# A change to a kernel

A Trainium2 kernel in raw Bass for eight cores. Each change is traced through the code before it is run; then its result is given, and at the end why.

## The inputs

From the reference program:

~~~python
D_MODEL = 1024
BATCH = 8
SEQ = 2048
DEPTH = 1
DEC_BATCH = 128
DEC_SEQ = 8
D_CONF = D_MODEL
CONF_K = 31
D_RNN = 5 * D_MODEL // 4
RNN_BLOCKS = 8
RNN_BLK = D_RNN // RNN_BLOCKS
RNN_K = 4
LRU_C = 8.0
D_FF = 3 * D_MODEL
FFN_K = 3
N_MOD = 6
EPS = 1e-6
IN_SPLITS = [D_CONF, 2 * D_CONF, 2 * D_CONF + D_RNN, 2 * D_CONF + 2 * D_RNN, 2 * D_CONF + 2 * D_RNN + D_MODEL]
D_IN = 2 * D_CONF + 2 * D_RNN + 2 * D_MODEL
def setup_inputs(seed: int = 0) -> dict:
    key = jax.random.key(seed)
    ks = jax.random.split(key, 40)
    f32 = jnp.float32
    nrm = lambda k, shape, scale: jax.random.normal(k, shape, f32) * scale
    L = DEPTH
    u_a = jax.random.uniform(ks[0], (L, D_RNN), f32, 0.9, 0.999)
    s = u_a ** (1.0 / LRU_C)
    lru_lambda = jnp.log(s / (1.0 - s))
    return {
        "x_prompt": nrm(ks[1], (BATCH, SEQ, D_MODEL), 1.0),
        "x_sample": nrm(ks[2], (DEC_BATCH, DEC_SEQ, D_MODEL), 1.0),
        "state_conf_conv": nrm(ks[3], (L, DEC_BATCH, CONF_K - 1, D_CONF), 0.5),
        "state_rnn_conv": nrm(ks[4], (L, DEC_BATCH, RNN_K - 1, D_RNN), 0.5),
        "state_rnn_h": nrm(ks[5], (L, DEC_BATCH, D_RNN), 0.5),
        "state_ffn_conv": nrm(ks[6], (L, DEC_BATCH, FFN_K - 1, 2 * D_FF), 0.5),
        "c_prompt": nrm(ks[7], (BATCH, D_MODEL), 1.0),
        "c_sample": nrm(ks[8], (DEC_BATCH, D_MODEL), 1.0),
        "w_ada": nrm(ks[9], (L, D_MODEL, N_MOD * D_MODEL), 0.5 * D_MODEL ** -0.5),
        "b_ada": nrm(ks[10], (L, N_MOD * D_MODEL), 0.02),
        "g_norm1": 1.0 + nrm(ks[11], (L, D_MODEL), 0.02),
        "w_in": nrm(ks[12], (L, D_MODEL, D_IN), D_MODEL ** -0.5),
        "w_conf_dw": nrm(ks[13], (L, CONF_K, D_CONF), CONF_K ** -0.5),
        "b_conf_dw": nrm(ks[14], (L, D_CONF), 0.02),
        "g_conf_ln": 1.0 + nrm(ks[15], (L, D_CONF), 0.02),
        "b_conf_ln": nrm(ks[16], (L, D_CONF), 0.02),
        "w_conf_out": nrm(ks[17], (L, D_CONF, D_MODEL), D_CONF ** -0.5),
        "w_rnn_conv": nrm(ks[18], (L, RNN_K, D_RNN), RNN_K ** -0.5),
        "b_rnn_conv": nrm(ks[19], (L, D_RNN), 0.02),
        "w_rg": nrm(ks[20], (L, RNN_BLOCKS, RNN_BLK, RNN_BLK), RNN_BLK ** -0.5),
        "b_rg": nrm(ks[21], (L, D_RNN), 0.02),
        "w_ig": nrm(ks[22], (L, RNN_BLOCKS, RNN_BLK, RNN_BLK), RNN_BLK ** -0.5),
        "b_ig": nrm(ks[23], (L, D_RNN), 0.02),
        "lru_lambda": lru_lambda,
        "w_rnn_out": nrm(ks[24], (L, D_RNN, D_MODEL), D_RNN ** -0.5),
        "w_out": nrm(ks[25], (L, D_MODEL, D_MODEL), D_MODEL ** -0.5),
        "g_norm2": 1.0 + nrm(ks[26], (L, D_MODEL), 0.02),
        "w_up": nrm(ks[27], (L, D_MODEL, 2 * D_FF), D_MODEL ** -0.5),
        "w_ffn_dw": nrm(ks[28], (L, FFN_K, 2 * D_FF), FFN_K ** -0.5),
        "b_ffn_dw": nrm(ks[29], (L, 2 * D_FF), 0.02),
        "w_down": nrm(ks[30], (L, D_FF, D_MODEL), D_FF ** -0.5),
        "g_final": 1.0 + nrm(ks[31], (D_MODEL,), 0.02),
    }
~~~

## The kernel

This version passes the check below. Parts that the changes do not touch are left out, as marked.

~~~python
import contextlib
import numpy as np
import concourse.bass as bass
import concourse.mybir as mybir
from concourse.bass_utils import run_bass_kernel_spmd
F32 = mybir.dt.float32
BF16 = mybir.dt.bfloat16
AF = mybir.ActivationFunctionType
ALU = mybir.AluOpType
NCORES = 8
D = 1024
T = 2048
NS = 16
TS = 8
DR = 1280
DFF = 3072
NPASS = 2
EPS = 1e-6
KC = 31
PVO = {}
_o = 0
for _n, _w in [("g1", 8), ("g2", 8), ("gf", 8), ("bcd", 8), ("gln", 8), ("bln", 8),
# ... lines 23 to 26 left out
NPV = _o
STO = {}
# ... lines 29 to 33 left out
NST = _o
def gate_klist():
    out = []
    for j in range(10):
        lo, hi = 128 * j, 128 * j + 127
        g_lo, g_hi = lo // 160, hi // 160
        k_lo, k_hi = (160 * g_lo) // 128, (160 * g_hi + 159) // 128
        out.append(list(range(k_lo, k_hi + 1)))
    return out
KLIST = gate_klist()
PW = (896, 1152)
W = (1024, 1152)
CBASE = (0, 1024)
NCMAX = 1152
class Tile:
    def __init__(self, t, c0, cn, ns):
        self.t, self.c0, self.cn, self.ns = t, c0, cn, ns
        self.pn = cn - ns
    def of(self, buf, ch):
        return buf[:, ch, self.c0:self.c0 + self.cn]
NB = (4 + 112 + NS * 5, 4 + 144)
NV = (128, 144)
NW = (192, 144)
LTILES = ((0, 512), (512, 512)), ((0, 432), (432, 432), (864, 288))
TILES = ([Tile(0, 0, 512, 0), Tile(1, 512, 512, 128)], [Tile(t, 384 * t, 384, 0) for t in range(3)])
def by_phase(ap, n):
    return ap.rearrange("p (q n) -> p n q", n=n)
def by_sample(ap):
    return ap.rearrange("p (s t) -> p s t", t=TS)
class Counts:
    def __init__(self, known=None):
        self.known = known
        self.n = {}
        self.at_ = {}
        self.sems = {}
    def up(self, sem, *key):
        self.n[sem] = self.n.get(sem, 0) + 1
        self.at_[key] = (sem, self.n[sem])
        return 1
    def landed(self, sem, *key):
        self.n[sem] = self.n.get(sem, 0) + 16
        self.at_[key] = (sem, self.n[sem])
        return 16
    def also(self, key, *other):
        self.at_[other] = self.at_[key]
    def at(self, *key):
        if self.known is None:
            return self.sems["none"], 0
        sem, v = self.known[key]
        return self.sems[sem], v
class Gate:
    def __init__(self, e):
        self.e = e
        self.met = {}
    def wait_ge(self, sem, v):
        if v > self.met.get(sem.name, 0):
            self.met[sem.name] = v
            self.e.wait_ge(sem, v)
class Step:
    def __init__(self, kind, p, i=0, t=0):
        self.kind, self.p, self.i, self.t = kind, p, i, t
        self.w, self.ps, self.tb, self.stt = [], {}, {}, []
NWB, PF = 11, 9
NRX = 7
GD = 8
class Plan:
    def __init__(self):
        self.steps = []
        self.slabs = []
        self.slab_of = {}
        self.last_use = {}
        self.npsum = 0
        self.ngt = 0
        self.nft = 0
        self.nht = 0
        self.nst = 0
        self.sq_user = None
        self.rstd = {}
        self.lnstt = {}
        self.bias_bank = self.npsum
        self.npsum += 1
        for t in range(2):
            self.step("xn", 0, 0, t)
        self.sq(0, 1, 0)
        self.stat(0, 1, 0)
        for k in range(4):
            self.ada(8 + k)
            self.ada(k)
            self.nrm(0, 1, 0, k)
        self.sq(0, 1, 1)
        self.stat(0, 1, 1)
        for k in range(4):
            self.nrm(0, 1, 1, k)
        for k in range(4, 8):
            self.ada(8 + k)
            self.ada(k)
            for t in range(2):
                self.nrm(0, 1, t, k)
        self.nrms(0, 1)
        self.step("states", 0)
        self.step("conf in", 0)
        for p in range(NPASS):
            self.mix(p)
            self.ffn(p)
    def step(self, kind, p, i=0, t=0):
        s = Step(kind, p, i, t)
        self.steps.append(s)
        return s
    def slab(self, s, key, kc=8):
        if key not in self.slab_of:
            self.slab_of[key] = len(self.slabs)
            self.slabs.append((key[1:], kc))
        s.w.append(self.slab_of[key])
        self.last_use[self.slab_of[key]] = s
    def bank(self, s, key, n=1):
        s.ps[key] = self.npsum
        self.npsum += n
    def gt(self, s, key=0):
        s.tb[key] = self.ngt
        self.ngt += 1
    def ft(self, s, key=0):
        s.tb[key] = self.nft
        self.nft += 1
    def ht(self, s):
        s.tb[0] = self.nht
        self.nht += 1
    def sq(self, p, w, t):
        s = self.step("sq", p, w, t)
        s.before = self.sq_user
        self.sq_user = ("stat", p, w, t)
    def stat(self, p, w, t):
        s = self.step("stat", p, w, t)
        self.bank(s, 0)
        s.stt = [self.nst]
        self.nst += 1
        self.rstd[p, w, t] = s.stt[0]
    def ada(self, fc):
        s = self.step("ada", 0, fc)
        self.slab(s, (0, "w_ada", fc))
        self.bank(s, 0)
    def nrm(self, p, w, t, ch):
        s = self.step("nrm", p, ch, t)
        s.which = w
        s.stt = [self.rstd[p, w, t]]
        self.gt(s)
    def nrms(self, p, w):
        s = self.step("nrms", p, 0, 1)
        s.which = w
        s.stt = [self.rstd[p, w, 1]]
    def fin(self, p, t):
        for ch in range(8):
            self.step("fin", p, ch, t).stt = [self.rstd[p, 3, t]]
        self.step("store", p, 0, t)
    def proj(self, kind, p, i, key, kc=8):
        s = self.step(kind, p, i)
        self.slab(s, (p,) + key, kc)
        self.bank(s, 0, len(TILES[p]))
        return s
    def rx(self, p, j):
        s = self.proj("rx", p, j, ("w_in", 16 + j))
        self.ht(s)
        self.step("conv4", p, j).tb = s.tb
    def glu(self, p, ch):
        s = self.step("glu", p, ch)
        for n, key in (("g", 8 + ch), ("v", ch)):
            self.slab(s, (p, "w_in", key))
            self.bank(s, n, len(TILES[p]))
        self.ht(s)
    def mx(self, p, ch):
        for half in range(2):
            self.step("mx", p, ch, half)
    def conv(self, p, ch):
        for half in range(2):
            self.bank(self.step("conv", p, ch, half), 0, 2)
    def bounce(self, p, u, v):
        s = self.step("bounce", p)
        s.u, s.v = u, v
    def mga(self, p, f):
        self.proj("mga", p, f, ("w_in", 36 + f))
    def rnn(self, p, j):
        self.proj("rg", p, j, ("w_in", 26 + j))
        s = self.step("gates", p, j)
        for n, w in (("r", "w_rg"), ("i", "w_ig")):
            self.slab(s, (p, w, j), 3)
            self.bank(s, n, len(TILES[p]))
        self.step("sqrt", p, j)
    def lnsq(self, p, t):
        s = self.step("lnsq", p, 0, t)
        s.before = self.sq_user
        self.sq_user = ("ln stat", p, t)
    def lnstat(self, p, t):
        s = self.step("lnstat", p, 0, t)
        self.bank(s, "s")
        self.bank(s, "q")
        s.stt = [self.nst, self.nst + 1]
        self.nst += 2
        self.lnstt[p, t] = s.stt
    def ln(self, p, t):
        for ch in range(8):
            s = self.step("ln", p, ch, t)
            s.stt = self.lnstt[p, t]
            self.gt(s)
    def mix(self, p):
        nt = len(TILES[p])
        self.nht = 0
        left = list(range(16, 40)) if p == 0 else []
        def adas(n):
            for _ in range(n):
                if left:
                    self.ada(left.pop(0))
        for j in range(NRX):
            self.rx(p, j)
            if p > 0 and j < len(TILES[p - 1]):
                self.stat(p - 1, 3, j)
                if j + 1 < len(TILES[p - 1]):
                    self.sq(p - 1, 3, j + 1)
                self.fin(p - 1, j)
            if j in (2, 4):
                ch = j // 2 - 1
                self.step("halo", p, ch)
                self.glu(p, ch)
                self.bounce(p, ch, None)
        self.mx(p, 0)
        for j in range(9):
            if j < 2:
                for ch in range(2 + 3 * j, 5 + 3 * j):
                    self.step("halo", p, ch)
            self.rnn(p, j)
            if j < 8:
                self.conv(p, j)
            if j < 7:
                self.mx(p, j + 1)
            self.step("scan", p, j)
            if j < 6:
                self.glu(p, j + 2)
            if j < 8:
                self.bounce(p, j + 2 if j < 6 else None, j)
            if 1 <= j <= 3:
                self.rx(p, j + 6)
            if j > 5:
                self.mga(p, j - 2)
            adas(3)
        self.lnsq(p, 0)
        self.rnn(p, 9)
        self.mga(p, 7)
        self.lnstat(p, 0)
        self.step("scan", p, 9)
        self.lnsq(p, 1)
        self.mga(p, 0)
        self.lnstat(p, 1)
        self.ln(p, 0)
        self.mga(p, 1)
        if nt == 3:
            self.lnsq(p, 2)
            self.lnstat(p, 2)
        self.ln(p, 1)
        self.mga(p, 2)
        self.mga(p, 3)
        if nt == 3:
            self.ln(p, 2)
        self.step("xload", p)
        for f in range(8):
            self.proj("co", p, f, ("w_co", f))
            s = self.step("yb", p, f)
            self.slab(s, (p, "w_ro", f, 0), 5)
            self.slab(s, (p, "w_ro", f, 1), 5)
            self.slab(s, (p, "w_in", 44 + f))
            self.bank(s, "m", nt)
            self.bank(s, "y", nt)
            for t in range(nt):
                self.gt(s, t)
        for t in range(nt):
            for f in range(8):
                s = self.step("out", p, f, t)
                self.slab(s, (p, "w_out", f))
                self.bank(s, 0)
                if f == 1 and t > 0:
                    self.stat(p, 2, t - 1)
                if f >= 2 and t > 0:
                    self.nrm(p, 2, t - 1, f - 2)
            if t > 0:
                for ch in (6, 7):
                    self.nrm(p, 2, t - 1, ch)
            self.sq(p, 2, t)
    def up(self, p, n, v, t=None):
        s = self.step("up", p, 24 * v + n, t)
        self.slab(s, (p, "w_up", 24 * v + n))
        self.bank(s, 0, len(TILES[p]) if t is None else 1)
        if not t:
            self.ft(s)
            self.first[24 * v + n] = s.tb
        s.tb = self.first[24 * v + n]
        s.sl = 2 * (n % 2) + v
    def taps(self, p, n, v):
        s = self.step("taps", p, 24 * v + n)
        s.tb = self.first[24 * v + n]
        s.sl = 2 * (n % 2) + v
    def mul(self, p, n):
        s = self.step("mul", p, n)
        s.tb = {"g": self.first[n][0], "v": self.first[24 + n][0]}
    def down(self, p, q, f, t=None):
        s = self.step("down", p, f, t)
        s.q = q
        self.slab(s, (p, "w_dn", q, f))
        self.bank(s, 0, len(TILES[p]) if t is None else 1)
    def ffn(self, p):
        nt = len(TILES[p])
        self.nft = 0
        self.first = {}
        for t in range(nt):
            for n in (0, 1):
                for v in (0, 1):
                    self.up(p, n, v, t)
            if t == 0:
                self.stat(p, 2, nt - 1)
                if p == 0:
                    self.nrms(p, 2)
                for ch in range(8):
                    self.nrm(p, 2, nt - 1, ch)
        self.taps(p, 0, 0)
        self.taps(p, 0, 1)
        self.taps(p, 1, 0)
        self.mul(p, 0)
        self.taps(p, 1, 1)
        left = list(range(40, 48)) if p == 0 else []
        for n in range(2, 24):
            self.up(p, n, 0)
            self.taps(p, n, 0)
            self.mul(p, n - 1)
            self.up(p, n, 1)
            self.taps(p, n, 1)
            if left:
                self.ada(left.pop(0))
            if n >= 9:
                self.down(p, (n - 9) // 8, (n - 9) % 8)
            if p + 1 < NPASS and n == 17:
                self.step("xn", p + 1, 0, 0)
            if p + 1 < NPASS and n == 22:
                self.sq(p + 1, 1, 0)
            if p + 1 < NPASS and n == 23:
                self.stat(p + 1, 1, 0)
        self.mul(p, 23)
        self.down(p, 1, 7)
        if p + 1 < NPASS:
# ... lines 378 to 380 left out
            for ch in range(8):
                self.nrm(p + 1, 1, 0, ch)
            for f in range(8):
                self.down(p, 2, f)
                if f >= 4 and f - 3 < nn:
                    self.sq(p + 1, 1, f - 3)
                if f >= 5 and f - 4 < nn:
                    self.stat(p + 1, 1, f - 4)
                    for ch in range(8):
                        self.nrm(p + 1, 1, f - 4, ch)
            self.sq(p, 3, 0)
        else:
            for t in range(nt):
                for f in range(8):
                    self.down(p, 2, f, t)
                    if f == 1 and t > 0:
                        self.stat(p, 3, t - 1)
                        self.fin(p, t - 1)
# ... lines 399 to 402 left out
    def __init__(self, ps, c0, cn, t, sh, s=False):
        self.ps, self.c0, self.cn, self.t, self.sh, self.s = ps, c0, cn, t, sh, s
    def of(self, buf):
        return self.sh(buf[:, self.c0:self.c0 + self.cn])
def build_program(nc, dram, known):
    plan = Plan()
    C = Counts(known)
    top = [16640]
    def alloc(name, shape, dt, at=None):
        nb = int(np.prod(shape[1:])) * (4 if dt == F32 else 2)
        nb = (nb + 63) // 64 * 64
        if at is None:
            at = top[0]
            top[0] += nb
        assert at + nb <= 229376, (name, at + nb)
        ends[name] = at + nb
        return nc.alloc_sbuf_tensor_at(name, list(shape), dt, offset=at).ap()
    ends = {}
    PV = alloc("PV", [128, NPV], F32)
    CNEG = alloc("CNEG", [128, 20], F32)
    HB = alloc("HB", [128, 20], F32)
    HBA = alloc("HBA", [128, 8], F32)
    MSKF = alloc("MSKF", [128, 128], F32)
    CTs = alloc("CTs", [128, 8, 17], F32)
    MSK = alloc("MSK", [128, 128], BF16)
    BH = alloc("BH", [128, 16], BF16)
    BD = alloc("BD", [128, 8], F32)
    BM = alloc("BM", [128, 1], F32)
    ONES = alloc("ONES", [128, 128], BF16)
    CTb = alloc("CTb", [128, 8, 17], BF16)
    MOD = alloc("MOD", [128, 48, 17], F32)
    ST = alloc("ST", [128, NST], F32)
    CSN = alloc("CSN", [128, 8, NS * TS], BF16)
    UH = alloc("UH", [128, 8, 32], BF16)
    WT = alloc("WT", [128, 64, 40], BF16)
    RXH = alloc("RXH", [128, 10, 3], BF16)
    UPH = alloc("UPH", [128, 48, 2], BF16)
    HCAR = alloc("HCAR", [128, 10], F32)
    FX = alloc("FX", [128, 16], F32)
    FG = alloc("FG", [128, NS * TS], F32)
    EPSB = alloc("EPSB", [128, 1], F32)
    H = alloc("H", [128, 8, NCMAX], BF16)
    WB = alloc("WB", [128, NWB, 8 * 128], BF16)
    vat = top[0]
    STAT = [alloc("STAT%d" % i, [128, 512], F32) for i in range(4)]
    V8 = [alloc("V8%d" % i, [128, 8, 144], BF16, at=vat + 2304 * i) for i in range(3)]
    gat = top[0]
    GT = [alloc("GT%d" % i, [128, 512], F32) for i in range(4)]
    uat = top[0]
    SQ = alloc("SQ", [128, 8, 512], BF16)
    xat = top[0]
    X = alloc("X", [128, 8, NCMAX], F32)
    yat = top[0]
    YA = alloc("YA", [128, 8, NCMAX], BF16)
    rat = top[0]
    top[0] = xat
    BT = [[alloc("B%s%d" % (n, i), [128, NCMAX], F32) for n in ("R", "I", "A")] for i in range(2)]
    MX = [alloc("MX0", [128, 20, 128], BF16), alloc("MX1", [128, 20, 128], BF16, at=gat)]
# ... lines 461 to 463 left out
    FT = [alloc("FT%d" % i, [128, NCMAX], F32) for i in range(4)]
    top[0] = rat
    UC = alloc("UC", [128, 8, 8 * NB[0]], BF16)
    RX = alloc("RX", [128, NRX, 3 + PW[1]], BF16)
    hat = top[0]
    HG = alloc("HG", [128, 10, NCMAX], BF16)
    CSB = alloc("CSB", [128, 8, NS * 32], BF16, at=hat + 6 * 2 * NCMAX)
    top[0] = rat
    GV = alloc("GV", [128, 24, NCMAX], BF16)
    UPB = alloc("UPB", [128, 4, 2 + PW[1]], BF16)
    FS = alloc("FS", [128, 8, NS * TS], F32, at=rat + 20 * 2 * NCMAX)
    XN = [[alloc("XN00", [128, 8, 512], F32, at=yat), alloc("XN01", [128, 8, 512], F32, at=rat)],
          [alloc("XN10", [128, 8, 384], F32, at=rat), alloc("XN11", [128, 8, 384], F32, at=rat + 12288),
           alloc("XN12", [128, 8, 384], F32, at=yat)]]
    PS = nc.alloc_psum_tensor("psb", [128, 8 * 512], F32).ap()
    def pv(name, i, w=1):
        o = PVO[name] + i
        return PV[:, o:o + w]
    def st(name):
        o, w = STO[name]
        return ST[:, o:o + w]
    def ps1(n, cn):
        return PS[:, (n % 8) * 512:(n % 8) * 512 + cn]
# ... lines 487 to 505 left out
    def cut(p, part):
        if p > 0 or part.c0 + part.cn <= PW[0]:
            return [part]
        n = PW[0] - part.c0
        return [Part(part.ps[:, 0:n], part.c0, n, part.t, same),
                Part(by_sample(part.ps[:, n:n + NS * TS]), PW[0], NS * TS, part.t, by_sample, True)]
    def parts(p, n0):
        return [c for r in runs(p, n0) for c in cut(p, r)]
    def flat(p):
        a = [Part(None, 0, PW[p], len(TILES[p]) - 1, same)]
        if p == 0:
            a.append(Part(None, PW[0], NS * TS, 1, by_sample, True))
        return a
    def one(p, t, n):
        tl = TILES[p][t]
        return Part(ps1(n, tl.cn), tl.c0, tl.cn, t, same)
    def windows(buf2, h, part, j):
        if part.s:
            o = h + PW[0]
            return buf2[:, o:o + NS * (h + TS)].rearrange("p (s w) -> p s w", w=h + TS)[:, :, j:j + TS]
        return part.sh(buf2[:, part.c0 + j:part.c0 + j + part.cn])
    def hist_s(buf2, h, j, n):
        o = h + PW[0]
        return buf2[:, o:o + NS * (h + TS)].rearrange("p (s w) -> p s w", w=h + TS)[:, :, j:j + n]
    def old(p, ch):
        return UC[:, ch, 0:8 * NB[p]].rearrange("p (q n) -> p q n", n=NB[p])[:, :, 0:4]
    def final(p, ch):
        n = PW[p] // 8
        return UC[:, ch, 0:8 * NB[p]].rearrange("p (q n) -> p q n", n=NB[p])[:, :, n:n + 4]
    def samples(ch):
        return UC[:, ch, 0:8 * NB[0]].rearrange("p (q n) -> p q n", n=NB[0])[:, :, 116:196].rearrange("p q (s w) -> p q s w", w=5)
    def mod_s(sec, ch):
        return MOD[:, sec * 8 + ch, 0:16].unsqueeze(2).to_broadcast([128, NS, TS])
    def mod_p(sec, ch):
        return MOD[:, sec * 8 + ch, 16:17]
    def wsrc(m):
        key, kc = plan.slabs[m]
        return dram[key[0]][key[1]] if len(key) == 2 else dram[key[0]][key[1], key[2]]
    def wb(m):
        return WB[:, m % NWB, :].rearrange("p (k f) -> p k f", f=128)
    SEMS = ["none", "consts", "fs_in", "rs_in", "h_in", "cs_in", "wt_in", "cs_old", "cs_new", "st_out", "x_in", "xn_in0", "xn_in1", "xn_in2",
# ... lines 547 to 553 left out
    def pe_program(e):
        g = Gate(e)
        def bank(n):
            if n >= 8:
                g.wait_ge(*C.at("bank free", n - 8))
        def proj(s, sem, name, unit, ks, rhs, ready, ts=None):
            p = s.p
            n = unit
            for tl in (TILES[p] if ts is None else ts):
                bank(n)
                for x, (m, k) in enumerate(ks):
                    g.wait_ge(*C.at("slab in", m))
                    ready(x, tl)
                    mm = e.matmul(ps1(n, tl.cn), lhsT=wb(m)[:, k, :], rhs=rhs(x, tl), start=x == 0, stop=x == len(ks) - 1)
                mm.then_inc(C.sems[sem], C.up(sem, name, p, s.i, tl.t))
                n += 1
            for m, k in ks:
                if plan.last_use[m] is s:
                    C.also((name, p, s.i, tl.t), "slab", m)
        def k8(m):
            return [(m, k) for k in range(8)]
        def h_ready(p, which):
            def ready(k, tl):
                g.wait_ge(*C.at("H", p, which, k, tl.t))
                if tl.ns:
                    g.wait_ge(*C.at("H s", p, which))
            return ready
# ... lines 581 to 587 left out
        for s in plan.steps:
# ... lines 589 to 597 left out
            elif kind == "ada":
# ... lines 599 to 606 left out
                C.also(("ada", i), "slab", m)
            elif kind == "rx":
                proj(s, "pe_rnn", "rx", s.ps[0], k8(s.w[0]), h_of, h_ready(p, 1))
            elif kind == "rg":
                proj(s, "pe_rnn", "rg", s.ps[0], k8(s.w[0]), h_of, h_ready(p, 1))
            elif kind == "gates":
                kl = KLIST[i]
                for m, n in zip(s.w, ("r", "i")):
                    proj(s, "pe_rnn", "gate " + n, s.ps[n], [(m, k) for k in range(len(kl))],
                         lambda x, tl: tl.of(RX, kl[x] % NRX),
                         lambda x, tl: g.wait_ge(*C.at("xr", p, kl[x])))
            elif kind == "glu":
                proj(s, "pe_conf", "glu g", s.ps["g"], k8(s.w[0]), h_of, h_ready(p, 1))
                proj(s, "pe_conf", "glu v", s.ps["v"], k8(s.w[1]), h_of, h_ready(p, 1))
            elif kind == "conv":
                h = s.t
# ... lines 623 to 662 left out
    def act_program(e):
        g = Gate(e)
        def ft(p, n):
            if n >= 4:
                g.wait_ge(*C.at("FT read", p, n - 4))
            return FT[n % 4]
        def ht(p, n):
            if n >= 2:
                g.wait_ge(*C.at("HT read", p, n - 2))
            return FT[n % 2]
        def free(s, key, p, name, t=None):
            for x in range(len(TILES[p]) if t is None else 1):
                C.also(name, "bank free", s.ps[key] + x)
# ... lines 676 to 683 left out
        for s in plan.steps:
            p, i, kind = s.p, s.i, s.kind
            if kind == "sq":
# ... lines 687 to 689 left out
                for ch in range(8):
                    if i == 1:
                        g.wait_ge(*C.at("XN", p, s.t))
                        src = XN[p][s.t][:, ch, :]
                    else:
                        g.wait_ge(*C.at("X" if i == 2 else "X3", p, ch, s.t))
                        src = tl.of(X, ch)
                    e.activation(out=SQ[:, ch, 0:tl.cn], in_=src, func=AF.Square).then_inc(C.sems["act_norm"], C.up("act_norm", "SQ", p, i, s.t, ch))
            elif kind == "stat":
# ... lines 699 to 708 left out
                e.activation(out=rs, in_=rs, func=AF.Exp, scale=-0.5).then_inc(C.sems["act_norm"], C.up("act_norm", "rstd", n))
            elif kind == "nrm":
                tl = TILES[p][s.t]
                n = s.tb[0]
# ... lines 713 to 717 left out
            elif kind == "ada":
# ... lines 719 to 726 left out
                C.also(("bank free", s.ps[0]), "mod", i)
            elif kind == "rx":
                j = i % NRX
                for t in range(len(TILES[p])):
                    g.wait_ge(*C.at("nrm read", p, t))
                f = ht(p, s.tb[0])
                if i >= NRX:
                    g.wait_ge(*C.at("gate i", p, i - NRX + 1, len(TILES[p]) - 1))
                    g.wait_ge(*C.at("bx", p, i - NRX))
                for c in parts(p, s.ps[0]):
                    g.wait_ge(*C.at("rx", p, i, c.t))
                    e.activation(out=windows(RX[:, j, :], 3, c, 3), in_=c.ps, func=AF.Copy).then_inc(C.sems["act_rnn"], C.up("act_rnn", "RX", p, i))
                    e.activation(out=c.of(f), in_=c.ps, func=AF.Identity, bias=pv("brc", i), scale=pv("wrc", i * 4 + 3)).then_inc(
                        C.sems["act_rnn"], C.up("act_rnn", "tap3", p, i))
                free(s, 0, p, ("tap3", p, i))
            elif kind == "rg":
                if p == 0 and i >= 6:
                    g.wait_ge(*C.at("CSB read"))
                for c in runs(p, s.ps[0]):
# ... lines 746 to 748 left out
            elif kind == "gates":
                TR, TI, TA = BT[i % 2]
# ... lines 751 to 769 left out
            elif kind == "sqrt":
                TR = BT[i % 2][0]
                g.wait_ge(*C.at("a2", p, i))
                e.activation(out=TR[:, 0:W[p]], in_=TR[:, 0:W[p]], func=AF.Sqrt, bias=0.25, scale=-0.25).then_inc(
                    C.sems["act_rnn"], C.up("act_rnn", "mult", p, i))
            elif kind == "glu":
                f = ht(p, s.tb[0])
                for c in runs(p, s.ps["g"]):
                    g.wait_ge(*C.at("glu g", p, i, c.t))
                    e.activation(out=c.of(f), in_=c.ps, func=AF.Tanh, scale=0.5).then_inc(C.sems["act_conf"], C.up("act_conf", "glu tanh", p, i))
                free(s, "g", p, ("glu tanh", p, i))
            elif kind == "conv":
                h = s.t
# ... lines 783 to 865 left out
    def dve_program(e):
        g = Gate(e)
        def gt(n):
            if n >= 4:
                g.wait_ge(*C.at("GT read", n - 4))
            return GT[n % 4]
# ... lines 872 to 913 left out
        for s in plan.steps:
            p, i, kind = s.p, s.i, s.kind
            if kind == "ada" and i // 8 in (1, 4):
                g.wait_ge(*C.at("mod", i))
                e.tensor_scalar(out=MOD[:, i, :], in0=MOD[:, i, :], scalar1=1.0, scalar2=pv("g1" if i // 8 == 1 else "g2", i % 8), op0=ALU.add, op1=ALU.mult).then_inc(
                    C.sems["dve_mod"], C.up("dve_mod", "mod scale", i))
            elif kind == "nrm":
                tl = TILES[p][s.t]
                sc, sh = (1, 0) if s.which == 1 else (4, 3)
                n = s.stt[0]
                tb = gt(s.tb[0])
                rs = STAT[n % 4]
                src = XN[p][s.t][:, i, :] if s.which == 1 else tl.of(X, i)
                g.wait_ge(*C.at("rstd", n))
                g.wait_ge(*C.at("mod scale", sc * 8 + i))
                if s.which == 1 and p > 0:
                    g.wait_ge(*C.at("up", p - 1, 47, len(TILES[p - 1]) - 1))
                if s.which == 2:
                    g.wait_ge(*C.at("mgb", p, 7, len(TILES[p]) - 1))
                e.scalar_tensor_tensor(out=tb[:, 0:tl.pn], in0=src[:, 0:tl.pn], scalar=mod_p(sc, i), in1=rs[:, 0:tl.pn], op0=ALU.mult, op1=ALU.mult).then_inc(
                    C.sems["dve_norm"], C.up("dve_norm", "scaled", p, s.which, i, s.t))
                if i == 7 and not tl.ns:
                    C.also(("scaled", p, s.which, i, s.t), "STAT read", n)
                    if s.which == 1:
                        C.also(("scaled", p, s.which, i, s.t), "nrm read", p, s.t)
            elif kind == "nrms":
                tl = TILES[p][1]
                sc, sh = (1, 0) if s.which == 1 else (4, 3)
                n = s.stt[0]
                o = tl.pn
                src = XN[p][1][:, :, o:tl.cn] if s.which == 1 else X[:, :, tl.c0 + o:tl.c0 + tl.cn]
                g.wait_ge(*C.at("rstd", n))
                if s.which == 2:
# ... lines 947 to 961 left out
                if s.which == 1:
                    C.also(("H s", p, s.which), "nrm read", p, 1)
            elif kind == "conv4":
                f = FT[s.tb[0] % 2]
                j = i % NRX
                g.wait_ge(*C.at("RX halo", p, i))
                g.wait_ge(*C.at("tap3", p, i))
                for c in flat(p):
# ... lines 970 to 979 left out
                C.also(("tap", p, i, c.s, 0), "xr", p, i)
            elif kind == "glu":
                f = FT[s.tb[0] % 2]
                for c in parts(p, s.ps["v"]):
                    g.wait_ge(*C.at("glu v", p, i, c.t))
                    g.wait_ge(*C.at("glu tanh", p, i))
                    e.scalar_tensor_tensor(out=c.of(f), in0=c.of(f), scalar=1.0, in1=c.ps, op0=ALU.add, op1=ALU.mult).then_inc(
                        C.sems["dve_conf"], C.up("dve_conf", "glu", p, i))
                for x in range(len(TILES[p])):
                    C.also(("glu", p, i), "bank free", s.ps["v"] + x)
            elif kind == "mx":
                h = s.t
# ... lines 992 to 1004 left out
            elif kind == "scan":
                TR, TI, TA = BT[i % 2]
                w = W[p]
                xr = RX[:, i % NRX, 0:w]
                g.wait_ge(*C.at("mult", p, i))
                e.scalar_tensor_tensor(out=TI[:, 0:w], in0=TI[:, 0:w], scalar=1.0, in1=TR[:, 0:w], op0=ALU.add, op1=ALU.mult).then_inc(
# ... lines 1011 to 1093 left out
            elif kind == "taps":
                f = FT[s.tb[0] % 4]
                g.wait_ge(*C.at("UPB halo", p, i))
                g.wait_ge(*C.at("tap2", p, i))
                for c in flat(p):
# ... lines 1099 to 1123 left out
    def pool_program(e):
        g = Gate(e)
        sent = [0]
        def loads(s):
            for m0 in s.w:
                while sent[0] < min(len(plan.slabs), m0 + PF):
                    m = sent[0]
                    sent[0] += 1
                    kc = plan.slabs[m][1]
                    if m >= NWB:
                        g.wait_ge(*C.at("slab", m - NWB))
                    e.dma_start(out=WB[:, m % NWB, 0:kc * 128], in_=wsrc(m)).then_inc(
                        C.sems["w_in%d" % (m % NWB)], C.landed("w_in%d" % (m % NWB), "slab in", m))
# ... lines 1137 to 1141 left out
        for s in plan.steps:
# ... lines 1143 to 1145 left out
            if kind == "conf in":
                e.dma_start(out=CSB, in_=dram["cs_in"]).then_inc(C.sems["cs_in"], C.landed("cs_in", "CSB"))
                e.dma_start(out=WT, in_=dram["wt"]).then_inc(C.sems["wt_in"], C.landed("wt_in", "WT"))
            elif kind == "halo":
                if p == 0:
                    g.wait_ge(*C.at("nrm read", 0, 1))
                    g.wait_ge(*C.at("CSB"))
                    e.memset(old(0, i), 0.0).then_inc(C.sems["pool_conf"], C.up("pool_conf", "UC zero", i))
                    e.tensor_scalar(out=samples(i)[:, :, :, 0:4], in0=CSB[:, i, :].rearrange("p (q s w) -> p q s w", s=NS, w=4), scalar1=2.0, scalar2=None,
                                    op0=ALU.mult).then_inc(C.sems["pool_conf"], C.up("pool_conf", "UC halo", p, i))
                    C.also(("UC halo", p, i), "CSB read")
                else:
                    g.wait_ge(*C.at("down2", p - 1, 7, len(TILES[p - 1]) - 1))
                    for t in range(len(TILES[p])):
                        g.wait_ge(*C.at("nrm read", p, t))
                    g.wait_ge(*C.at("conf saved", p - 1, i))
                    e.tensor_copy(out=old(p, i), in_=UH[:, i, :].rearrange("p (q n) -> p q n", n=4)).then_inc(C.sems["pool_conf"], C.up("pool_conf", "UC halo", p, i))
            elif kind == "bounce" and s.u is not None:
                i = s.u
                g.wait_ge(*C.at("UC", p, i))
# ... lines 1166 to 1170 left out
                else:
                    o, _ = STO["conf_p"]
                    e.tensor_scalar(out=ST[:, o + i * 32:o + (i + 1) * 32].rearrange("p (q n) -> p q n", n=4), in0=final(p, i), scalar1=0.5, scalar2=None,
                                    op0=ALU.mult).then_inc(C.sems["pool_conf"], C.up("pool_conf", "conf saved", p, i))
                if p == 0 and i == 7:
                    g.wait_ge(*C.at("conf new", 7))
                    e.dma_start(out=dram["cs_new"], in_=CSN).then_inc(C.sems["cs_new"], C.landed("cs_new", "cs new"))
            elif kind == "glu":
                f = FT[s.tb[0] % 2]
                g.wait_ge(*C.at("glu", p, i))
                for c in flat(p):
                    fb = f[:, c.c0:c.c0 + c.cn].rearrange("p (n q) -> p n q", q=8)
# ... lines 1183 to 1188 left out
                C.also(("UC", p, i), "HT read", p, s.tb[0])
            elif kind == "rx":
                j = i % NRX
                for t in range(len(TILES[p])):
                    g.wait_ge(*C.at("nrm read", p, t))
                if i >= NRX:
                    g.wait_ge(*C.at("gate i", p, i - NRX + 1, len(TILES[p]) - 1))
                    g.wait_ge(*C.at("bx", p, i - NRX))
                    g.wait_ge(*C.at("RX saved", p, i - NRX))
                if p == 0:
                    g.wait_ge(*C.at("rs in"))
                    o, _ = STO["rconv_s"]
                    iv = ST[:, o + i * 48:o + (i + 1) * 48].rearrange("p (s w) -> p s w", w=3)
                    e.memset(RX[:, j, 0:3], 0.0).then_inc(C.sems["pool_rnn"], C.up("pool_rnn", "RX zero", i))
                    e.tensor_copy(out=hist_s(RX[:, j, :], 3, 0, 3), in_=iv).then_inc(C.sems["pool_rnn"], C.up("pool_rnn", "RX halo", p, i))
                else:
                    g.wait_ge(*C.at("down2", p - 1, 7, len(TILES[p - 1]) - 1))
                    g.wait_ge(*C.at("RX saved", p - 1, i))
                    e.tensor_copy(out=RX[:, j, 0:3], in_=RXH[:, i, :]).then_inc(C.sems["pool_rnn"], C.up("pool_rnn", "RX halo", p, i))
            elif kind == "conv4":
                j = i % NRX
                g.wait_ge(*C.at("RX", p, i))
                if p == 0:
                    g.wait_ge(*C.at("RX halo", p, i))
                    o, _ = STO["rconv_s"]
                    dv = ST[:, o + i * 48:o + (i + 1) * 48].rearrange("p (s w) -> p s w", w=3)
                    e.tensor_copy(out=dv, in_=hist_s(RX[:, j, :], 3, 8, 3)).then_inc(C.sems["pool_rnn"], C.up("pool_rnn", "RX saved s", p, i))
                if not last:
                    e.tensor_copy(out=RXH[:, i, :], in_=RX[:, j, PW[p]:PW[p] + 3]).then_inc(C.sems["pool_rnn"], C.up("pool_rnn", "RX saved", p, i))
                else:
                    o, _ = STO["rconv_p"]
                    e.tensor_copy(out=ST[:, o + i * 3:o + (i + 1) * 3], in_=RX[:, j, PW[p]:PW[p] + 3]).then_inc(C.sems["pool_rnn"], C.up("pool_rnn", "RX saved", p, i))
            elif kind == "up" and not s.t:
                n = i % 24
                o, _ = STO["ffn_s"]
                if n == 0:
                    g.wait_ge(*C.at("yb", p, 7, len(TILES[p]) - 1))
                    g.wait_ge(*C.at("RX saved", p, 9))
                else:
                    if n >= 2:
                        g.wait_ge(*C.at("tapped", p, i - 2))
                        g.wait_ge(*C.at("UPB saved", p, i - 2))
                if p == 0:
                    g.wait_ge(*C.at("fs in"))
                    e.memset(UPB[:, s.sl, 0:2], 0.0).then_inc(C.sems["pool_ffn"], C.up("pool_ffn", "UPB zero", i))
                    iv = ST[:, o + i * 32:o + (i + 1) * 32].rearrange("p (s w) -> p s w", w=2)
                    e.tensor_copy(out=hist_s(UPB[:, s.sl, :], 2, 0, 2), in_=iv).then_inc(C.sems["pool_ffn"], C.up("pool_ffn", "UPB halo", p, i))
                else:
                    g.wait_ge(*C.at("UPB saved", p - 1, i))
                    e.tensor_copy(out=UPB[:, s.sl, 0:2], in_=UPH[:, i, :]).then_inc(C.sems["pool_ffn"], C.up("pool_ffn", "UPB halo", p, i))
            elif kind == "taps":
                o, _ = STO["ffn_s"]
                g.wait_ge(*C.at("UPB", p, i))
                if p == 0:
                    g.wait_ge(*C.at("UPB halo", p, i))
                    dv = ST[:, o + i * 32:o + (i + 1) * 32].rearrange("p (s w) -> p s w", w=2)
                    e.tensor_copy(out=dv, in_=hist_s(UPB[:, s.sl, :], 2, 8, 2)).then_inc(C.sems["pool_ffn"], C.up("pool_ffn", "UPB saved s", p, i))
                if not last:
                    e.tensor_copy(out=UPH[:, i, :], in_=UPB[:, s.sl, PW[p]:PW[p] + 2]).then_inc(C.sems["pool_ffn"], C.up("pool_ffn", "UPB saved", p, i))
                else:
                    o2, _ = STO["ffn_p"]
                    e.tensor_copy(out=ST[:, o2 + i * 2:o2 + (i + 1) * 2], in_=UPB[:, s.sl, PW[p]:PW[p] + 2]).then_inc(C.sems["pool_ffn"], C.up("pool_ffn", "UPB saved", p, i))
        for j in range(10):
            g.wait_ge(*C.at("h_s", j))
            g.wait_ge(*C.at("h_p", j))
            g.wait_ge(*C.at("RX saved", NPASS - 1, j))
            g.wait_ge(*C.at("RX saved s", 0, j))
        for ch in range(8):
            g.wait_ge(*C.at("conf saved", NPASS - 1, ch))
        for c in range(48):
            g.wait_ge(*C.at("UPB saved", NPASS - 1, c))
            g.wait_ge(*C.at("UPB saved s", 0, c))
        e.dma_start(out=dram["st"], in_=ST).then_inc(C.sems["st_out"], C.landed("st_out", "st out"))
        g.wait_ge(*C.at("cs new"))
        g.wait_ge(*C.at("st out"))
    def sp_program(e):
        g = Gate(e)
        for s in plan.steps:
            p, i, kind = s.p, s.i, s.kind
            if kind == "xn":
                tl = TILES[p][s.t]
                if p > 0 and s.t == 0:
                    g.wait_ge(*C.at("down0", p - 1, 7, len(TILES[p - 1]) - 1))
                if p > 0 and s.t == 1:
                    g.wait_ge(*C.at("GV", p - 1, 23))
                    g.wait_ge(*C.at("down1", p - 1, 7, len(TILES[p - 1]) - 1))
                if p == 0 and s.t == 1:
                    g.wait_ge(*C.at("XN", 0, 0))
                c0 = CBASE[p] + tl.c0
                e.dma_start(out=XN[p][s.t], in_=dram["xT"][:, :, c0:c0 + tl.cn]).then_inc(
                    C.sems["xn_in%d" % s.t], C.landed("xn_in%d" % s.t, "XN", p, s.t))
            elif kind == "states":
                g.wait_ge(*C.at("ada", 7))
                for name, key in (("rs_in", "rconv_s"), ("h_in", "h_s"), ("fs_in", "ffn_s")):
                    e.dma_start(out=st(key), in_=dram[name]).then_inc(C.sems[name], C.landed(name, name[:-3] + " in"))
                e.dma_start(out=dram["cs_old"], in_=dram["cs_in"]).then_inc(C.sems["cs_old"], C.landed("cs_old", "cs old"))
            elif kind == "bounce":
                nb, nv = NB[p], NV[p]
                if s.u is not None:
                    g.wait_ge(*C.at("UC", p, s.u))
                    g.wait_ge(*C.at("UC halo", p, s.u))
                    e.dma_start(out=dram["u%d" % p][s.u].rearrange("g (c q) n -> (g c) (q n)", q=8), in_=UC[:, s.u, 0:8 * nb]).then_inc(
                        C.sems["u_out"], C.landed("u_out", "U out", p, s.u))
                if s.v is not None:
                    g.wait_ge(*C.at("V8", p, s.v, 1))
                    e.dma_start(out=dram["v%d" % p][s.v].rearrange("g c n -> c g n"), in_=V8[s.v % 3][:, :, 0:nv]).then_inc(
                        C.sems["v_out"], C.landed("v_out", "V out", p, s.v))
                if s.u is not None:
                    if s.u >= 3:
                        g.wait_ge(*C.at("conv", p, s.u - 3, 1))
                    else:
                        g.wait_ge(*C.at("stat", 0, 1, 1) if p == 0 else C.at("stat", p - 1, 3, len(TILES[p - 1]) - 1))
                        if p > 0:
                            for t in range(len(TILES[p - 1])):
                                g.wait_ge(*C.at("y out", p - 1, t))
                    g.wait_ge(*C.at("U out", p, s.u))
                    e.dma_start(out=U8[s.u % 3][:, :, 0:nb], in_=dram["u%d" % p][s.u].rearrange("g c n -> c g n")).then_inc(
                        C.sems["u_in"], C.landed("u_in", "U8", p, s.u))
                if s.v is not None:
                    g.wait_ge(*C.at("conf saved", p, s.v))
                    g.wait_ge(*C.at("V out", p, s.v))
                    e.dma_start(out=UC[:, s.v, 0:8 * nv], in_=dram["v%d" % p][s.v].rearrange("g (c q) n -> (g c) (q n)", q=8)).then_inc(
                        C.sems["v_in"], C.landed("v_in", "VC", p, s.v))
            elif kind == "xload":
                g.wait_ge(*C.at("HG", p, 9))
                g.wait_ge(*C.at("conv", p, 7, 1))
                e.dma_start(out=X[:, :, 0:W[p]], in_=dram["xT"][:, :, CBASE[p]:CBASE[p] + W[p]]).then_inc(C.sems["x_in"], C.landed("x_in", "X in", p))
            elif kind == "store":
                tl = TILES[p][s.t]
                c0 = CBASE[p] + tl.c0
                g.wait_ge(*C.at("y", p, 7, s.t))
                e.dma_start(out=dram["yT"][:, :, c0:c0 + tl.cn], in_=X[:, :, tl.c0:tl.c0 + tl.cn]).then_inc(
                    C.sems["y_out%d" % s.t], C.landed("y_out%d" % s.t, "y out", p, s.t))
        for t in range(3):
            g.wait_ge(*C.at("y out", NPASS - 1, t))
        g.wait_ge(*C.at("cs old"))
    with contextlib.ExitStack() as stack:
        for name in SEMS:
            C.sems[name] = stack.enter_context(nc.semaphore(name))
        with nc.Block() as block:
            @block.tensor
            def _(e):
                pe_program(e)
            @block.scalar
            def _(e):
                act_program(e)
            @block.vector
            def _(e):
                dve_program(e)
            @block.gpsimd
            def _(e):
                pool_program(e)
            @block.sync
            def _(e):
                sp_program(e)
    return C.at_
def make_nc():
    nc = bass.Bass("TRN2", target_bir_lowering=False)
    dram = {}
    def din(name, shape):
        dram[name] = nc.dram_tensor(name, list(shape), F32, kind="ExternalInput").ap()
    din("xT", [128, 8, T + NS * TS])
    din("cT", [128, 8, 17])
    din("cs_in", [128, 8, NS * 32])
    din("wt", [128, 64, 40])
    din("rs_in", [128, 10 * NS * 3])
    din("h_in", [128, 10 * NS])
    din("fs_in", [128, 48 * NS * 2])
# ... lines 1357 to 1367 left out
    dram["yT"] = nc.dram_tensor("yT", [128, 8, T + NS * TS], F32, kind="ExternalOutput").ap()
    dram["st"] = nc.dram_tensor("st", [128, NST], F32, kind="ExternalOutput").ap()
    for i in range(NPASS):
        dram["u%d" % i] = nc.dram_tensor("u%d" % i, [8, 8, 128, NB[i]], BF16).ap()
        dram["v%d" % i] = nc.dram_tensor("v%d" % i, [8, 8, 128, NV[i]], BF16).ap()
    dram["cs_old"] = nc.dram_tensor("cs_old", [128, 8, NS * 32], F32, kind="ExternalOutput").ap()
    dram["cs_new"] = nc.dram_tensor("cs_new", [128, 8, NS * TS], F32, kind="ExternalOutput").ap()
    return nc, dram
_CACHE = {}
def get_nc():
    if "nc" not in _CACHE:
        nc, dram = make_nc()
        known = build_program(nc, dram, None)
        nc, dram = make_nc()
        build_program(nc, dram, known)
        _CACHE["nc"] = nc
    return _CACHE["nc"]
def fm(a, nch):
    a = np.asarray(a)
    lead = a.shape[:-1]
    a = a.reshape(lead + (nch, 128))
    nd = a.ndim
    perm = (nd - 1, nd - 2) + tuple(range(nd - 2))
    return np.ascontiguousarray(a.transpose(perm))
def slab(w, kc):
    K, Fd = w.shape
    a = w.reshape(kc, 128, Fd // 128, 128).transpose(2, 1, 0, 3)
    return np.ascontiguousarray(a).reshape(Fd // 128, 128, kc * 128)
def kernel(x_prompt, x_sample, state_conf_conv, state_rnn_conv, state_rnn_h, state_ffn_conv,
# ... lines 1397 to 1400 left out
    A = lambda v: np.asarray(v, dtype=f32)
    x_prompt, x_sample = A(x_prompt), A(x_sample)
    pvv = np.zeros((128, NPV), f32)
    def put(name, arr):
        w = arr.reshape(128, -1).shape[1]
        pvv[:, PVO[name]:PVO[name] + w] = arr.reshape(128, -1)
# ... lines 1407 to 1430 left out
    def gate_slab(wg):
        full = np.zeros((DR, DR), f32)
        for g in range(8):
            full[g * 160:(g + 1) * 160, g * 160:(g + 1) * 160] = wg[g]
        out = np.zeros((10, 128, 3, 128), f32)
        for j in range(10):
            for t, k in enumerate(KLIST[j]):
                out[j, :, t, :] = full[k * 128:(k + 1) * 128, j * 128:(j + 1) * 128]
        return out.reshape(10, 128, 3 * 128)
# ... lines 1440 to 1469 left out
    def unfm(a):
        nd = a.ndim
        perm = tuple(range(2, nd)) + (1, 0)
        b = a.transpose(perm)
        return b.reshape(b.shape[:-2] + (b.shape[-2] * 128,))
# ... lines 1475 to 1494 left out
~~~

## The check

Each version is built for the chip and then run in the instruction-level simulator with its race detector on. The run must end, and the outputs must be finite and agree with the reference within bounds. A version can fail by a data race, a semaphore race, a deadlock, NaN or inf, wrong values, a read of memory that it has not written, or a refusal by the build. The simulator fills memory that was never written with NaN and refuses most reads of bytes that still belong to an earlier tile.

## Change 1, to the kernel above

~~~diff
--- before.py
+++ after.py
@@ -116,19 +116,18 @@
             self.step("xn", 0, 0, t)
         self.sq(0, 1, 0)
         self.stat(0, 1, 0)
-        for k in range(4):
+        for k in range(6):
             self.ada(8 + k)
             self.ada(k)
             self.nrm(0, 1, 0, k)
         self.sq(0, 1, 1)
         self.stat(0, 1, 1)
-        for k in range(4):
-            self.nrm(0, 1, 1, k)
-        for k in range(4, 8):
+        for k in range(6, 8):
             self.ada(8 + k)
             self.ada(k)
-            for t in range(2):
-                self.nrm(0, 1, t, k)
+            self.nrm(0, 1, 0, k)
+        for k in range(8):
+            self.nrm(0, 1, 1, k)
         self.nrms(0, 1)
         self.step("states", 0)
         self.step("conf in", 0)
@@ -241,23 +240,22 @@
             for _ in range(n):
                 if left:
                     self.ada(left.pop(0))
-        for j in range(NRX):
+        for j in range(3):
             self.rx(p, j)
             if p > 0 and j < len(TILES[p - 1]):
                 self.stat(p - 1, 3, j)
                 if j + 1 < len(TILES[p - 1]):
                     self.sq(p - 1, 3, j + 1)
                 self.fin(p - 1, j)
-            if j in (2, 4):
-                ch = j // 2 - 1
+            ch = j - (p > 0)
+            if 0 <= ch < 2:
                 self.step("halo", p, ch)
                 self.glu(p, ch)
                 self.bounce(p, ch, None)
         self.mx(p, 0)
         for j in range(9):
-            if j < 2:
-                for ch in range(2 + 3 * j, 5 + 3 * j):
-                    self.step("halo", p, ch)
+            if j < 6:
+                self.step("halo", p, j + 2)
             self.rnn(p, j)
             if j < 8:
                 self.conv(p, j)
@@ -268,11 +266,11 @@
                 self.glu(p, j + 2)
             if j < 8:
                 self.bounce(p, j + 2 if j < 6 else None, j)
-            if 1 <= j <= 3:
-                self.rx(p, j + 6)
+            if j < 7:
+                self.rx(p, j + 3)
             if j > 5:
                 self.mga(p, j - 2)
-            adas(3)
+            adas(1)
         self.lnsq(p, 0)
         self.rnn(p, 9)
         self.mga(p, 7)
@@ -293,6 +291,7 @@
             self.ln(p, 2)
         self.step("xload", p)
         for f in range(8):
+            adas(2)
             self.proj("co", p, f, ("w_co", f))
             s = self.step("yb", p, f)
             self.slab(s, (p, "w_ro", f, 0), 5)
@@ -1272,8 +1271,6 @@
                 if p > 0 and s.t == 1:
                     g.wait_ge(*C.at("GV", p - 1, 23))
                     g.wait_ge(*C.at("down1", p - 1, 7, len(TILES[p - 1]) - 1))
-                if p == 0 and s.t == 1:
-                    g.wait_ge(*C.at("XN", 0, 0))
                 c0 = CBASE[p] + tl.c0
                 e.dma_start(out=XN[p][s.t], in_=dram["xT"][:, :, c0:c0 + tl.cn]).then_inc(
                     C.sems["xn_in%d" % s.t], C.landed("xn_in%d" % s.t, "XN", p, s.t))
~~~

### Trace

1. The diff in order.
 - Prologue: `ada(8+k)`, `ada(k)`, `nrm(0,1,0,k)` now run for k 0..5 before `sq`/`stat(0,1,1)`, then k 6, 7. All eight `nrm(0,1,1,k)` follow. Touches banks, slabs, GT numbers, MOD.
 - `mix` lead-in: three `rx` instead of seven. `halo`/`glu`/`bounce` of channels 0, 1 come at j = 0, 1 (p=0) or j = 1, 2 (p=1). Touches UC, HT, U8.
 - Loop: `halo(j+2)` for j < 6.
 - Loop: `rx(j+3)` for j < 7, and `adas(1)`. Touches RX slots, HT numbers, slabs.
 - Output loop: `adas(2)` before each `co`.
 - SP: the wait on `XN 0,0` before the second load goes.

2. Prologue banks. `bias_bank` is 0, stat 1, the adas 2, 3, and so on. Pair k=3 takes 8 and 9, so `ada(11)` is still the first to wait for bank 0. The second stat moves from bank 10 to 14 and needs bank 6, an ada of k=2, already freed in step order. The total is 1+1+16+1 = 19, as before, so `mix(0)` starts at the same number.

3. Do the norm signals keep their meaning? `if i == 7 and not tl.ns:` attaches `STAT read` and `nrm read` for t=0 to channel 7, still the last t=0 channel on DVE. For t=1 `nrm read` hangs on `H s` in `nrms`, which still follows all t=1 channels. `mod scale` 8+i is made by an earlier ada step in each case. `sq(0,1,1)` still has `("stat",0,1,0)` before it. Keys are by name, so the count build follows the new order.

4. Removed SP wait. The targets are XN00 at `yat` (16384 B, below `rat`) and XN01 at `rat`: disjoint. The increments go to `xn_in0` and `xn_in1`. The Trainium skill, page DMA: Bandwidth & Descriptors, warns about two flights sharing one semaphore; here each has its own. ACT's `sq` waits `C.at("XN", p, s.t)`; DVE's `nrm` and `nrms` wait `rstd`, which ACT makes after that `sq`. Closed.

5. Can a gate matmul wait for an `xr` whose `rx` comes later on the same PE queue? KLIST by hand: 0:{0,1}, 1:{0,1,2}, 2:{1,2,3}, 3:{2,3,4}, 4:{3,4}, 5:{5,6}, 6:{5,6,7}, 7:{6,7,8}, 8:{7,8,9}, 9:{8,9}. Before `rnn(j)`, the steps have issued rx up to j+2.
 - j=0 needs 1 and has 2; j=3 needs 4 and has 5; j=5 needs 6 and has 7; j=8 needs 9, issued at j=6.
 
 No cycle.

6. RX reuse. rx 7 (slot 0) comes at j=4 and waits `gate i` 1 and `bx` 0; slot 0 is read by gates 0 and 1. rx 8 waits gate 2, `bx` 1; rx 9 waits gate 3, `bx` 2. All are earlier steps now. Pool also waits `RX saved`. Closed by `g.wait_ge(*C.at("gate i", p, i - NRX + 1, ...))`.

7. HT numbers interleave as glu(j+2), then rx(j+3). ACT's `ht` waits `HT read` of n-2, an earlier step; glu attaches it to `UC` on Pool. `HT read` for conv4 is in an omitted line. The last HT user is now rx 9 at j=6 instead of glu 7 at j=5. Can later users of that memory overtake? The placement of FT is partly omitted. `rnn(p,9)` needs `xr` 9, so ACT has waited on conv4 of rx 9 through PE once it has met gates 9; the ln steps and mga 0..3 come after. mga 4..6 run at j=6..8, and their guards are not printed, so a small doubt stays there.

8. Halos. halo(j+2) precedes glu(j+2) and bounce(j+2) in iteration j, so SP's `UC halo` wait is met by an earlier Pool step. CSB overlays HG rows from 6 on. `CSB read` ends at the last halo, channel 7, issued at j=5; ACT waits `if p == 0 and i >= 6` before row 6, at j=6. Just early enough, no cycle. UC rows overlay XN01, and `nrm read 0,1` guards them.

9. Pass 1 lead-in. `bounce(0)` on SP waits `stat(0,3,1)` and `y out` of tiles 0 and 1. fin(0,1), with its store, is emitted at j=1 before channel 0's halo. The offset `ch = j - (p > 0)` puts the bounce after that store; at j=0 ch is -1 and nothing is emitted. Without it SP would have blocked before its own store. Closed.

10. Conv and U8. conv(j) needs U8 j, sent at bounce in the lead-in for 0, 1 and at iteration j-2 later; u >= 3 waits conv(u-3). The order is as before. conv's two banks may wrap: in the old plan conv(0,0) began at 19+14+8+6 = 47, bank 7, so a wrap already occurs. New parity adds no new case.

11. Adas. 9 in the loop take 16..24; 15 remain; two per f take 25,26 at f=0 up to 39 at f=7. Their readers: `nrm` which=2 waits `mod scale` 32+i, in the out loop, after them; section 2 (16..23) is complete inside the loop. The ffn list 40..47 is untouched. All 24 are consumed. An omitted wait on a late `mod` before the `co` loop would hang, but none is printed.

12. Slabs. A step with w[x] loads up to w[x]+8 and so needs slab w[x]-3 released. In the yb triple, the third slab asks for the slab just before the step, the co slab. With two ada slabs per f nothing refers forward. w_out's repeated slabs keep their own order. Per f in pass 0 the banks are 1+1+2+2+2 = 8, so each bank waits on its counterpart of f-1, an earlier step. Closed.

13. Weighing. No printed wait of a moved step points at a later step, and the two `XN` loads each have their own counter. The riskiest access is the halos' read of CSB against HG rows from 6 on, closed by ACT's `CSB read` wait. The residue is omitted guards around mga, MX and BT. The forecast is a pass.

Verdict before the run: it passes the check (chance of passing: 85 in 100).

### Result

The version passed the check.

## Why change 1 passed

A near version deadlocked:

~~~text
DeadlockException: Deadlock detected!
simulate(): machine quiescent with 5 timeline(s) still parked — deadlock:
  Core 0: SP waits for an instruction of its own.
  Core 0: SP is stuck at I-15039 (EventSemaphore, just before kernel.py:1301): y_out1 (Sem115) is 0 and must be >= 16. SP I-15043 (DMACopy, kernel.py:1316) would add 16, but comes 4 instructions after this wait, on the same engine; 1 more instruction would add to it.
  Core 0: DVE is stuck at I-12364 (EventSemaphore, just before kernel.py:999): y_out1 (Sem115) is 0 and must be >= 16. SP I-15043 (DMACopy, kernel.py:1316) would add 16, but comes 4 instructions after I-15039, where SP is stuck; 1 more instruction would add to it.
[cut]
~~~

From that version to this one:

~~~diff
--- before.py
+++ after.py
@@ -248,8 +248,9 @@
                     self.sq(p - 1, 3, j + 1)
                 self.fin(p - 1, j)
-            if j < 2:
-                self.step("halo", p, j)
-                self.glu(p, j)
-                self.bounce(p, j, None)
+            ch = j - (p > 0)
+            if 0 <= ch < 2:
+                self.step("halo", p, ch)
+                self.glu(p, ch)
+                self.bounce(p, ch, None)
         self.mx(p, 0)
         for j in range(9):
~~~

The easiest place to break is SP's bounce of channel 0 in pass 1. For `s.u < 3` and p > 0, SP runs `g.wait_ge(*C.at("y out", p - 1, t))` for both tiles of pass 0. The only pass-0 increment of `y_out1` is SP's own store of tile 1, emitted by `self.fin(p - 1, j)` at j = 1.

The near version's `if j < 2:` put halo, glu and bounce of channel 0 at j = 0, before that store. SP then waited for an increment issued later in its own instruction stream. The message says so: SP at I-15039 needs `y_out1` at 16, and I-15043 would add 16 "but comes 4 instructions after this wait, on the same engine". DVE's wait at I-12364 for the same store is a consequence; its source line is left out.

Here `ch = j - (p > 0)` gives -1 at j = 0 in pass 1, so nothing is emitted, and 0 at j = 1, after the store. In pass 0 the offset is 0 and SP waits for `stat` instead. The deciding rule, that a wait cannot be met by a later instruction of the same engine's stream, comes from the code and the message.

On a chip. No chip run of this version is shown, and a pass in the simulator leaves that open.

The trace in hindsight. The forecast was right, and step 9 decided it: it names `ch = j - (p > 0)` and says SP "would have blocked before its own store", which is the near version's deadlock.

Step 12 is partly false: "Per f in pass 0 the banks are 1+1+2+2+2 = 8". Nine adas run in the loop and 15 remain, so f = 7 has only `ada(39)` and takes 7 banks; after it the match with f-1 shifts by one. The banks waited for still belong to earlier steps.

Step 7 left the guards of mga 4 to 6 open, and step 10 closed the conv bank wrap on "already occurs", with conv's lines left out; step 11 rested on no late `mod` wait being printed. The pass settles these for the simulator only.

To carry over. When steps are moved earlier in a plan that every engine walks in order, check for each wait that the increment it needs is not issued by a later step of the same engine, here SP's bounce against SP's store.
